# A change to a kernel

A Trainium2 kernel in Tile for eight cores. Each change is traced through the code before it is run; then its result is given, and at the end why.

## The inputs

From the reference program:

~~~python
D_MODEL = 1024
BATCH = 1
SEQ = 512
DEPTH = 2
GRID_W = 64
CTX_LEN = 256
N_MIXERS = 2
N_SSD_LAYERS = (DEPTH + 1) // 2
N_POOL_LAYERS = DEPTH // 2
EPS = 1e-6
SSD_D_INNER = 2 * D_MODEL
SSD_HEAD_DIM = 64
SSD_HEADS = SSD_D_INNER // SSD_HEAD_DIM
SSD_GROUPS = 8
SSD_HPG = SSD_HEADS // SSD_GROUPS
SSD_STATE = 128
SSD_CONV = 5
SSD_CHUNK = 128
SSD_BC_DIM = SSD_GROUPS * SSD_STATE
SSD_CONV_DIM = SSD_D_INNER + 2 * SSD_BC_DIM
SSD_IN_DIM = SSD_D_INNER + SSD_CONV_DIM + 2 * SSD_HEADS
POOL_WINDOWS = (2, 4, 8, 16)
POOL_GROUPS = len(POOL_WINDOWS)
POOL_GROUP_DIM = D_MODEL // POOL_GROUPS
PEER_HEADS = 8
PEER_NKEYS = 128
PEER_EXPERTS = PEER_NKEYS * PEER_NKEYS
PEER_DKEY = 256
PEER_HALF = PEER_DKEY // 2
PEER_TOPK = 16
PEER_BLOCK = 128
kernel_name = 'hybrid_ssd_pool_peer_dit'
~~~

The reference program's inputs, by name, type and shape, before any split over the cores:

~~~text
x: bfloat16 [1, 512, 1024]
c: bfloat16 [1, 1024]
ctx: bfloat16 [1, 256, 1024]
c_ctx: bfloat16 [1024]
mod_w: bfloat16 [2, 1024, 6144]
mod_b: bfloat16 [2, 6144]
norm_w: bfloat16 [2, 2, 1024]
ssd_in_w: bfloat16 [1, 1024, 6208]
ssd_conv_w: bfloat16 [1, 5, 4096]
ssd_conv_b: bfloat16 [1, 4096]
ssd_dt_bias: bfloat16 [1, 2, 32]
ssd_a_log: bfloat16 [1, 2, 32]
ssd_d: bfloat16 [1, 32]
ssd_norm_w: bfloat16 [1, 2048]
ssd_out_w: bfloat16 [1, 2048, 1024]
pool_w: bfloat16 [1, 4, 256, 256]
pool_scale: bfloat16 [1, 1024]
peer_q_w: bfloat16 [2, 1024, 2048]
peer_keys: bfloat16 [2, 8, 2, 128, 128]
peer_u: bfloat16 [2, 16384, 1024]
peer_v: bfloat16 [2, 16384, 1024]
final_norm_w: bfloat16 [1024]
~~~

## The kernel

This version passes the check below. Parts that the changes do not touch are left out, as marked.

~~~python
import numpy as np
import ml_dtypes
import concourse.bass as bass
from concourse import mybir
from contextlib import ExitStack
BF = mybir.dt.bfloat16
F32 = mybir.dt.float32
U32 = mybir.dt.uint32
I32 = mybir.dt.int32
AF = mybir.ActivationFunctionType
OP = mybir.AluOpType
AX = mybir.AxisListType
RG = [list(range(8))]
EPS = 1e-6
ds = bass.ds
NPB = ml_dtypes.bfloat16
RECTS = ((0, 1, 16), (1, 2, 8), (2, 4, 5), (4, 8, 3), (8, 16, 1))
NC = 54
def input_shard_spec():
    a = ("core_a", "core_b", "hbm")
    return {
        "peer_u": (None, a, None),
# ... lines 23 to 34 left out
def _consts():
# ... lines 36 to 48 left out
    iot = np.tile(np.repeat(127.0 - np.arange(128, dtype=np.float32), 16)[None], (128, 1))
    rank = np.tile(np.repeat(15.0 - np.arange(16, dtype=np.float32), 16)[None], (128, 1))
# ... lines 51 to 56 left out
    ci = np.tile(np.array(codes, np.int32)[None], (128, 1))
# ... lines 58 to 61 left out
        def win(n):
            m = np.zeros((n, n), np.float32)
            for t in range(n):
                a, b = max(t - lo, 0), min(t + hi + 1, n)
                m[t, a:b] = 1.0 / (b - a)
            return m
# ... lines 68 to 75 left out
def _body(tc, ins, outs, dbg=None):
    nc = tc.nc
    V, S, G, T, SY = nc.vector, nc.scalar, nc.gpsimd, nc.tensor, nc.sync
    if dbg is None:
        def _nodbg(*a):
            pass
# ... lines 82 to 96 left out
    with cp as cpool, wp as wpool, pp as psum:
        def mm_ps(shape=(128, 512), dt=F32, tag="mm", bufs=4):
            return psum.tile(list(shape), dt, name=tag, tag=tag, bufs=bufs)
        def tp_ps(shape, dt=BF):
            return psum.tile(list(shape), dt, name="tp", tag="tp", bufs=2)
        def sm_ps(shape, dt=F32):
            return psum.tile(list(shape), dt, name="sm", tag="sm", bufs=2)
        cb = cpool.tile([128, 256], BF, name="cb")
        identb = cb[:, 0:128]
        onesb = cb[:, 128:256]
        io = cpool.tile([128, 2304], BF, name="io")
        iot = io[:, 0:2048].rearrange("p (n t) -> p n t", t=16)
        rank = io[:, 2048:2304].rearrange("p (a k) -> p a k", k=16)
        ci = cpool.tile([128, 128 + NC], I32, name="ci")
        vc = cpool.tile([128, 128], F32, name="vc")
        vc2 = cpool.tile([128, 42], F32, name="vc2")
        selid = cpool.tile([128, 64], BF, name="selid")
        idf = cpool.tile([128, 128], F32, name="idf")
        epst = cpool.tile([128, 2], F32, name="epst")
        V.memset(epst[:], EPS)
        mall0 = cpool.tile([128, 8, 32], F32, name="mall0")
        m0v = cpool.tile([128, 16, 2], F32, name="m0v")
        mrs = cpool.tile([128, 80], F32, name="mrs")
        xT = cpool.tile([128, 8, 64], F32, name="xT")
        gsn = cpool.tile([128, 2, 8], F32, name="gsn")
        def nw(l, n):
            return vc[:, (l * 2 + n) * 8:(l * 2 + n) * 8 + 8]
        def mcol(l, c):
            o = l * 48 + c * 8 - 16
            return mrs[:, o:o + 8]
        def rsqrt(pool, ap, scale, shape, tg):
            m_ = pool.tile(shape, F32, name="rq_m" + tg)
            S.activation(m_[:], ap, AF.Ln, bias=epst[0:shape[0], 0:1], scale=scale)
            rq[0] = S.activation(m_[:], m_[:], AF.Exp, scale=-0.5)
            return m_
        def table(after=None, name="natural_log_exp_and_others"):
            t_ = S.preload_act_table_set(name)
            if after is not None:
                tc.add_manual_dep(t_.ins, after.ins.name, nosync, reason="after the last use of the other table")
        UT = wpool.tile([128, 8, 2048], BF, name="UT")
        QW = wpool.tile([128, 2, 8, 256], BF, name="QW")
        KT = wpool.tile([128, 4, 128], BF, name="KT")
        NU = 12
# ... lines 140 to 144 left out
        def keep_warm(n, after, ps=None):
            w_ps = ps or mm_ps()
            for i in range(n):
                w_ = T.matmul(w_ps[:], lhsT=QW[:, 0, 0, 0:128], rhs=QW[:, 0, 0:2, :].rearrange("p a b -> p (a b)"), start=True, stop=True)
                if i == 0:
                    tc.add_manual_dep(w_.ins, after.ins.name, nosync, reason="fills a wait")
        W = {}
        nosync = mybir.DependencyInfo(mybir.DependencyClass.NoSync, mybir.DependencyReason.DATA)
        def load_v(l, gate):
            VW = W["pool"].tile([128, 16, 1024], BF, name="VW", tag="VW")
            W["V"] = VW
            vv = ins["peer_v"][l].rearrange("(e p) d -> p e d", p=128)
            V.tensor_copy(VW[0:1, :, 0:1].rearrange("p (a b) c -> p a (b c)", b=2)[:, :, 0:1], gate.unsqueeze(1).to_broadcast([1, 8, 1]))
            for j in range(8):
                d = (sdma if j else SY.dma_start)(out=VW[:, j * 2:(j + 1) * 2, :], in_=vv[:, j * 2:(j + 1) * 2, :])
                if j == 0:
                    behind[0] = d
        def sdma(**kw):
            d = SY.dma_start(**kw)
            tc.add_manual_dep(d.ins, behind[0].ins.name, nosync, reason="queued behind the exchange")
            return d
        def un_tile():
            return wpool.tile([128, 1024], BF, name="un", bufs=NU)
        def load_qk():
            kn = un_tile()
            sdma(out=kn[:, 0:512].rearrange("p (a c) -> p a c", a=4), in_=ins["peer_keys"].rearrange("l h k n c -> n (l h k) c"))
            kp = tp_ps([128, 4, 128])
            for i in range(4):
                T.transpose(kp[:, i, :], kn[:, i * 128:(i + 1) * 128], identb)
            S.copy(KT[:], kp[:])
            sdma(out=selid[:], in_=sd_d[ds(pid, 1), :, :].rearrange("o p t -> (o p) t"))
            qv = ins["peer_q_w"].rearrange("l (k p) n -> l p k n", p=128)
            for l in range(2):
                sdma(out=QW[:, l], in_=qv[l])
        def load_u(l, es, after=None, evs=(None, None)):
            uv = ins["peer_u"][l].rearrange("(e p) d -> p e d", p=128)
            for e in es:
                un = un_tile()
                sdma(out=un[:], in_=uv[:, e, :])
                up = mm_ps((128, 8, 128), BF) if e % 2 else tp_ps([128, 8, 128])
                for k in range(8):
                    t_ = T.transpose(up[:, k, :], un[:, k * 128:(k + 1) * 128], identb)
                    if k == 0 and after is not None:
                        tc.add_manual_dep(t_.ins, after.ins.name, nosync, reason="fills the gaps of the critical path")
                last_t[0] = t_
                act = e % 5 in (1, 4)
                c_ = (S.copy if act else V.tensor_copy)(UT[:, :, e * 128:(e + 1) * 128], up[:])
                if evs[act] is not None:
                    tc.add_manual_dep(c_.ins, evs[act].ins.name, nosync, reason="the critical path goes first")
        def tok_rstd(pool, src, n):
            sq = pool.tile([128, 8, 48], BF, name="sqg", tag="gs_", bufs=3)
            S.activation(sq[:, :, 0:n], src, AF.Square)
            ss = sm_ps([64, 1])
            for k in range(8):
                T.matmul(ss[0:n, :], lhsT=sq[:, k, 0:n], rhs=onesb[:, 0:1], start=(k == 0), stop=(k == 7))
            return rsqrt(pool, ss[0:n, :], 1.0 / 1024, [n, 1], "t%d" % n)
        def gathered(pool, src, n, name):
            if n * 8 <= 128:
                dst = pool.tile([n * 8, 1024], BF, name=name, tag="gs_", bufs=3)
                o_, pat = dst[:], "R p f -> S (R p) f"
            else:
                dst = pool.tile([n, 8, 1024], BF, name=name, tag="gra")
                o_, pat = dst[:], "R p f -> S p R f"
            with tc.collective(replica_groups=RG, shared_outs=[o_], sems=1) as cc:
                inc = cc.remote_dma_broadcast_einops(o_, src, remote_sem=cc.sems[0], repeat=pat)
                cc.wait_inc(cc.sems[0], inc, acquire=[o_])
            return dst
        def rms_mod(l, pool, shift_c, fill):
            sq = pool.tile([128, 8, 64], BF, name="sq")
            for h in range(2):
                S.activation(sq[:, h * 4:h * 4 + 4], xT[:, h * 4:h * 4 + 4], AF.Square)
            gs = gsn[:, l]
            xg = pool.tile([128, 8, 64], F32, name="xg")
            for h in range(2):
                hs = slice(h * 4, h * 4 + 4)
                G.tensor_tensor(out=xg[:, hs], in0=xT[:, hs], in1=gs[:, hs].unsqueeze(2).to_broadcast([128, 4, 64]), op=OP.mult)
            ss = sm_ps([128, 64])
            for k in range(8):
                s_mm = T.matmul(ss[:], lhsT=onesb, rhs=sq[:, k, :], start=(k == 0), stop=(k == 7))
            rstd = rsqrt(pool, ss[:], 1.0 / 1024, [128, 64], "a")
            if l:
                load_u(1, range(8, 11), after=anchor[0], evs=(lastx[0], rq[0]))
            rb = rstd[:].unsqueeze(1).to_broadcast([128, 4, 64])
            hb = pool.tile([128, 2, 4, 64], BF, name="hb")
            for h in range(2):
                hs = slice(h * 4, h * 4 + 4)
                V.tensor_tensor(out=xg[:, hs], in0=xg[:, hs], in1=rb, op=OP.mult)
                hb_i = V.tensor_tensor(out=hb[:, h], in0=xg[:, hs], in1=mcol(l, shift_c)[:, hs].unsqueeze(2).to_broadcast([128, 4, 64]), op=OP.add)
            if l == 0:
                load_u(0, range(6, 11), after=anchor[0], evs=(hb_i, rq[0]))
            fill(s_mm, (hb_i, rq[0]))
            if l:
                keep_warm(6, last_t[0])
            return hb
        with tc.sbuf_pool(name="ssd", bufs=1) as sp:
            cf = sp.tile([128, 528], F32, name="cf")
            identf, trif, ntrif, onesf = (cf[:, i * 128:(i + 1) * 128] for i in range(4))
            cb2 = sp.tile([128, 256], BF, name="cb2")
            mask2 = (cb2[:, 0:128], cb2[:, 128:256])
            ow = sp.tile([128, 2, 1024], BF, name="ow")
            hvr = sp.tile([1, 20], BF, name="hvr")
            dl = sp.tile([128, 8, 128], BF, name="dl")
            dr = sp.tile([128, 2, 4, 128], BF, name="dr")
            ee = sp.tile([128, 8, 512], BF, name="ee")
            dgd = sp.tile([128, 2, 128], BF, name="dgd")
            mw1 = sp.tile([128, 10240], BF, name="mw1")
            dts = sp.tile([128, 6, 8], F32, name="dts")
            dtw = sp.tile([128, 6, 8], F32, name="dtw")
            wu = sp.tile([128, 3, 6, 8], F32, name="wu")
            u2 = sp.tile([128, 8, 4], F32, name="u2")
            cx = sp.tile([128, 4, 512], BF, name="cx")
            cctx = sp.tile([128, 3, 256], BF, name="cctx")
            sz = sp.tile([128, 2, 512], BF, name="sz")
            xo = sp.tile([64, 1024], BF, name="xo")
            with tc.sbuf_pool(name="ssdb", bufs=1) as sb:
                iw = sb.tile([128, 8, 512], BF, name="iw")
                iwz = sp.tile([128, 8, 256], BF, name="iwz")
                iwd = sb.tile([128, 8, 64], BF, name="iwd")
                wv = ins["ssd_in_w"][0].rearrange("(k p) n -> p k n", p=128)
                hT = sp.tile([128, 8, 768], BF, name="hT")
                with tc.sbuf_pool(name="ssda", bufs=1) as sa:
                    xin = sa.tile([128, 6, 1024], BF, name="xin")
                    mw = sa.tile([128, 2048], BF, name="mw")
                    crow = sa.tile([128, 2], BF, name="crow")
                    vrow = sa.tile([128, 128], BF, name="vrow")
                    vrow2 = sa.tile([24, 128], BF, name="vrow2")
                    vrow3 = sp.tile([18, 128], BF, name="vrow3")
# ... lines 272 to 292 left out
                    ssq = sb.tile([128, 6], F32, name="ssq")
                    sqs = []
                    def sumsq(t):
                        sqd = sa.tile([128, 1024], BF, name="sqd", bufs=2)
                        if t not in (1, 4):
                            S.activation(sqd[:], xin[:, t], AF.Square, accum_out=ssq[:, t:t + 1])
                        else:
                            sq_i = V.scalar_tensor_tensor(out=sqd[:], in0=xin[:, t], scalar=1.0, in1=xin[:, t],
                                                   op0=OP.mult, op1=OP.mult, accum_out=ssq[:, t:t + 1])
                            sqs.append(sq_i)
                    for t in range(4):
                        sumsq(t)
                    scb = sp.tile([128, 2], BF, name="scb")
                    th_c = sa.tile([128, 2], F32, name="th_c")
                    S.activation(th_c[:], crow[:], AF.Exp, scale=-1.0)
                    V.tensor_scalar(th_c[:], th_c[:], 1.0, None, OP.add)
                    V.reciprocal(out=th_c[:], in_=th_c[:])
                    V.tensor_tensor(out=scb[:], in0=th_c[:], in1=crow[:], op=OP.mult)
                    warm_ps = mm_ps()
                    for i in range(3):
                        w_mm = T.matmul(warm_ps[:], lhsT=mw[:, 0:128], rhs=mw[:, 256:768], start=True, stop=True)
                    me = sp.tile([128, 16, 2], F32, name="me")
# ... lines 315 to 318 left out
                    tc.add_manual_dep(sqs[0].ins, me_i.ins.name, nosync, reason="order of arrival")
# ... lines 320 to 332 left out
                    mr_i = V.tensor_reduce(out=m0v[:].rearrange("p f v -> p (f v)"), in_=mall0[:].rearrange("p r f -> p f r"), axis=AX.X, op=OP.add)
                    V.tensor_tensor(out=m0v[:], in0=m0v[:], in1=vc[:, 32:48].unsqueeze(2).to_broadcast([128, 16, 2]), op=OP.add)
                    gsx = sb.tile([128, 2, 8], F32, name="gsx")
                    for v in range(2):
                        gsx_i = V.scalar_tensor_tensor(out=gsx[:, v], in0=m0v[:, 8:16, v], scalar=1.0, in1=nw(0, 0), op0=OP.add, op1=OP.mult)
                    dg = sa.tile([128, 6, 128], BF, name="dg")
                    def normalizers(a, b):
                        rsx = rsqrt(sb, ssq[:, a:b], 1.0 / 1024, [128, b - a], "x%d" % a)
                        for t in range(a, b):
                            dg_i = V.tensor_scalar(dg[:, t], identb, rsx[:, t - a:t - a + 1], None, OP.mult)
                            if True:
                                tc.add_manual_dep(dg_i.ins, gsx_i.ins.name, nosync, reason="order of arrival")
                    normalizers(0, 4)
                    iwdt = sb.tile([128, 8, 2, 4], BF, name="iwdt")
                    first = lambda i_: tc.add_manual_dep(i_.ins, mr_i.ins.name, nosync, reason="Pool waits for the exchange first")
# ... lines 348 to 362 left out
                    def warm(n):
                        for i in range(n):
                            w_ = T.matmul(warm_ps[:], lhsT=mw[:, 0:128], rhs=mw[:, 256:768], start=True, stop=True)
                            if i == 0:
                                tc.add_manual_dep(w_.ins, me_mm.ins.name, nosync, reason="after the modulation vectors")
                    warm(7)
                    vt2 = sm_ps([128, 24], BF)
                    T.transpose(vt2[:], vrow2[:], identb[0:24, 0:24])
                    V.tensor_copy(vc2[:, 0:24], vt2[:])
                    warm(4)
                    dp1, dp2 = mm_ps(), mm_ps()
                    hps = {}
                    dtp = mm_ps([128, 6, 8])
                    for k in range(13):
                        kc, kd, ke, kl = k - 4, k - 5, k - 2, k - 3
                        if 0 <= ke < 8:
                            T.matmul(dp1[:], lhsT=iw[:, ke, 256:384], rhs=hT[:, ke, 0:512], start=(ke == 0), stop=(ke == 7))
                        if k < 8:
                            for k2 in (0, 1, 2) if k == 0 else (k + 2,) if k < 6 else ():
                                hps[k2] = hp = mm_ps() if k2 == 2 else tp_ps([128, 512], F32)
                                for t in range(4):
                                    T.matmul(hp[:, t * 128:(t + 1) * 128], lhsT=xin[:, t, k2 * 128:(k2 + 1) * 128], rhs=dg[:, t, :], start=True, stop=True)
# ... lines 385 to 391 left out
                            else:
                                S.activation(hT[:, k, 0:512], hp[:], AF.Identity, bias=m0v[:, k, 0:1], scale=gsx[:, 0, k:k + 1])
                        if k == 2:
                            for t in (4, 5):
                                sumsq(t)
                            tc.add_manual_dep(sqs[1].ins, ev_i.ins.name, nosync, reason="order of arrival")
# ... lines 398 to 424 left out
                    hv = sp.tile([128, 18], F32, name="hv")
# ... lines 426 to 432 left out
                diag = sb.tile([128, 20, 128], BF, name="diag")
                for m in (2, 3, 0, 1):
                    dia_i = G.tensor_tensor(out=diag[:, m * 5:m * 5 + 5], in0=identb.unsqueeze(1).to_broadcast([128, 5, 128]),
                                    in1=(vc2[:, 4 + m:14:2] if m < 2 else vc2[:, 12 + m:24:2]).unsqueeze(2).to_broadcast([128, 5, 128]), op=OP.mult)
                    tc.add_manual_dep(dia_i.ins, iwdt_i.ins.name, nosync, reason="dt goes first")
                px = sb.tile([128, 4, 516], BF, name="px")
                pc = sb.tile([128, 3, 260], BF, name="pc")
# ... lines 440 to 447 left out
                def proj(m, ctxp=True):
                    p1 = mm_ps() if m else p0
                    for k in range(8 if m else 0):
                        T.matmul(p1[:], lhsT=iw[:, k, m * 128:(m + 1) * 128], rhs=hT[:, k, 0:512], start=(k == 0), stop=(k == 7))
                    S.copy(px[:, m, 2:514], p1[:])
                    if ctxp:
                        proj_ctx(m)
                def proj_ctx(m):
                    p2 = mm_ps()
                    for k in range(8):
                        T.matmul(p2[:, 0:256], lhsT=iw[:, k, m * 128:(m + 1) * 128], rhs=hT[:, k, 512:768], start=(k == 0), stop=(k == 7))
                    S.copy(pc[:, m, 2:258], p2[:, 0:256])
                def conv(m, on_ctx):
                    p3 = mm_ps()
                    n = 256 if on_ctx else 512
                    for k in range(5):
                        T.matmul(p3[:, 0:n], lhsT=diag[:, m * 5 + k, :], rhs=pc[:, m, k:k + n] if on_ctx else px[:, m, k:k + n],
                                 start=(k == 0), stop=(k == 4))
                    def silu():
                        S.activation(cctx[:, m, :] if on_ctx else cx[:, m, :], p3[:, 0:n], AF.Silu, bias=vc2[:, m:m + 1])
                    return silu
                e1 = sb.tile([128, 6, 8], F32, name="e1")
                ae = sb.tile([128, 8], F32, name="ae")
# ... lines 471 to 475 left out
                av = sb.tile([128, 6, 8], F32, name="av")
                V.scalar_tensor_tensor(out=av[:], in0=dts[:], scalar=-1.0, in1=ae[:].unsqueeze(1).to_broadcast([128, 6, 8]),
                                       op0=OP.mult, op1=OP.mult)
                lnd = sb.tile([128, 4, 8], F32, name="lnd")
# ... lines 480 to 483 left out
                mt = sd.tile([128, 4, 512], BF, name="mt")
                sin = sd.tile([128, 2, 4, 256], BF, name="sin")
                td = sd.tile([128, 2, 4, 256], BF, name="td")
                state = [None]
                def step(i):
# ... lines 489 to 496 left out
                    if i:
                        st = sd.tile([128, 512], F32, name="st", bufs=2)
# ... lines 499 to 508 left out
                def off(i):
                    o_ = mm_ps()
                    for d in range(2):
                        c = 3 - i if d else i
                        T.matmul(o_[:, d * 256:(d + 1) * 256], lhsT=cx[:, 3, c * 128:(c + 1) * 128], rhs=sin[:, d, c, :], start=True, stop=True)
                    V.tensor_tensor(out=td[:].rearrange("p d c q -> p (d c) q")[:, i:8 - i:7 - 2 * i, :].rearrange("p d (h q) -> p d h q", h=4),
                                    in0=o_[:].rearrange("p (d h q) -> p d h q", d=2, h=4),
                                    in1=u2[:, i:8 - i:7 - 2 * i, :].unsqueeze(3).to_broadcast([128, 2, 4, 64]), op=OP.mult)
                def gate(m, ks):
                    if ks[0] == 0:
                        zps[m] = mm_ps()
                    for k in ks:
                        T.matmul(zps[m][:], lhsT=iwz[:, k, m * 128:(m + 1) * 128], rhs=hT[:, k, 0:512], start=(k == 0), stop=(k == 7))
                def gate_out(m):
                    th = sp.tile([128, 512], F32, name="th", bufs=2)
                    S.activation(th[:], zps[m][:], AF.Tanh, scale=0.5)
                    G.tensor_scalar(th[:], th[:], 0.5, 0.5, OP.mult, OP.add)
                    V.tensor_tensor(out=sz[:, m, :], in0=zps[m][:], in1=th[:], op=OP.mult)
                zps = {}
                xw = sd.tile([128, 6, 2, 256], BF, name="xw")
                xt = sp.tile([128, 6, 3, 128], BF, name="xt")
                def tokens(c, dirs, eng):
                    src = cx[:, :, c * 128:(c + 1) * 128] if c < 4 else cctx[:, :, (c - 4) * 128:(c - 3) * 128]
                    tpx = tp_ps([128, 3, 128])
                    for m in range(3):
                        T.transpose(tpx[:, m, :], src[:, m, :], identb)
                    S.copy(xt[:, c], tpx[:])
                    nd = len(dirs)
                    eng.tensor_tensor(out=xw[:, c, dirs[0]:dirs[0] + nd].rearrange("p d (h q) -> p d h q", h=4),
                                      in0=xt[:, c, 0:2, :].rearrange("p a b -> p (a b)").rearrange("p (h q) -> p h q", h=4).unsqueeze(1).to_broadcast([128, nd, 4, 64]),
                                      in1=dtw[:, c, dirs[0] * 4:dirs[0] * 4 + nd * 4].rearrange("p (d h) -> p d h", d=nd).unsqueeze(3).to_broadcast([128, nd, 4, 64]),
                                      op=OP.mult)
                def decay(i):
                    r = i // 2 + (i % 2) * 4
                    d_ps = mm_ps()
                    T.matmul(d_ps[:], lhsT=dl[:, r, :], rhs=dr[:, r // 4].rearrange("p c l -> p (c l)"), start=True, stop=False)
                    T.matmul(d_ps[:], lhsT=identb, rhs=mask2[r // 4].unsqueeze(1).to_broadcast([128, 4, 128]), start=False, stop=True)
                    S.activation(ee[:, r, :], d_ps[:], AF.Exp)
                    if i % 2:
                        h = i // 2
                        G.tensor_tensor(out=ee[:, h], in0=ee[:, h], in1=ee[:, 4 + h], op=OP.add)
# ... lines 550 to 558 left out
                csb = sb.tile([128, 3, 6, 8], F32, name="csb")
# ... lines 560 to 562 left out
                csr = sb.tile([128, 2, 2, 4, 4], F32, name="csr")
# ... lines 564 to 585 left out
                rem = sb.tile([32, 2, 128], F32, name="rem")
                hi2 = sb.tile([32, 2, 128], BF, name="hi2")
                csp = sb.tile([96, 2, 128], BF, name="csp")
# ... lines 589 to 623 left out
                gt = sp.tile([128, 512], BF, name="gt")
# ... lines 625 to 628 left out
                me1 = sp.tile([128, 80], F32, name="me1")
                V.tensor_copy(me1[:], m2_ps[:])
                mall1 = sp.tile([128, 8, 80], F32, name="mall1")
# ... lines 632 to 673 left out
                vb = sp.tile([128, 2, 512], BF, name="vb")
                vsq = sp.tile([128, 2, 512], BF, name="vsq")
# ... lines 676 to 686 left out
            with tc.sbuf_pool(name="ssdd", bufs=1, reuse_waits="tile") as sd:
                halves = (range(0, 4), range(4, 9))
                ys = [sd.tile([128, 8, len(h), 64], BF, name="ys%d" % h[0]) for h in halves]
                yr = sd.tile([128, 72, 64], BF, name="yr")
                yrs = [yr[:, 0:32].rearrange("p (r n) t -> p r n t", r=8), yr[:, 32:72].rearrange("p (r n) t -> p r n t", r=8)]
                with tc.collective(replica_groups=RG, shared_outs=[yr[:]], sems=2) as cc:
                    for i, h in enumerate(halves):
                        for n in h:
                            o_ps = mm_ps()
                            for j in range(2):
                                o_mm = T.matmul(o_ps[:], lhsT=onesb if n == 8 else ow[:, j, n * 128:(n + 1) * 128],
# ... lines 698 to 700 left out
                            if n == 8:
                                S.copy(yn, o3)
                            elif n % 2:
                                V.tensor_scalar(yn, o3, mcol(0, 2)[:, n:n + 1], None, OP.mult)
                            else:
                                S.activation(yn, o3, AF.Copy, scale=mcol(0, 2)[:, n:n + 1])
                        inc = cc.remote_dma_broadcast_einops(yrs[i].rearrange("p r n t -> p r (n t)"), ys[i][:].rearrange("p s n t -> p s (n t)"),
                                                             remote_sem=cc.sems[i], rearrange="R P S F -> S P R F")
                        cc.wait_inc(cc.sems[i], inc, acquire=[yrs[i]])
                reds = []
                for i in range(2):
                    red = mm_ps()
                    n = len(halves[i]) * 64
                    for R in range(8):
                        r_mm = anchor[0] = T.matmul(red[:, 0:n], lhsT=identb, rhs=yrs[i][:, R].rearrange("p n t -> p (n t)"), start=(R == 0), stop=(R == 7))
                    reds.append(red)
                rs = rsqrt(sd, reds[1][:, 256:320], 1.0 / 2048, [128, 64], "y")
                yo = sd.tile([128, 8, 64], F32, name="yo")
                for i in range(2):
                    hs = slice(i * 4, i * 4 + 4)
                    V.tensor_tensor(out=yo[:, hs], in0=reds[i][:, 0:256].rearrange("p (n t) -> p n t", n=4),
                                    in1=rs[:].unsqueeze(1).to_broadcast([128, 4, 64]), op=OP.mult)
                    V.tensor_tensor(out=xT[:, hs], in0=xT[:, hs], in1=yo[:, hs], op=OP.add)
                dbg("xa0", xT[:])
        load_u(0, range(0, 6), after=o_mm)
        load_qk()
        stk = ExitStack()
        W["pool"] = stk.enter_context(tc.sbuf_pool(name="vw", bufs=1))
        sdma(out=io[:], in_=io_d[:, :])
        sdma(out=ci[:], in_=ci_d[:, :])
        NP = 4
        TP = 64 // NP
        def peer(l, fill, fill2, tail):
            with tc.sbuf_pool(name="peer%d" % l, bufs=1) as sp:
                hb = rms_mod(l, sp, 3, fill)
                dbg("hh%d" % l, hb[:].rearrange("p h k t -> p (h k) t"))
                ha = sp.tile([128, 2, 8, 4, 64], BF, name="ha", tag="ha")
# ... lines 738 to 742 left out
                def hk(k):
                    return ha[:, k // 4, :, k % 4, :]
                load_v(l, ha[0:1, 1, 0, 0, 0:1])
                qT = sp.tile([128, 2, 512], BF, name="qT")
                qps = [mm_ps() for _ in range(2)]
                for h in range(2):
                    for half in range(2):
                        for k in range(h * 4, h * 4 + 4):
                            T.matmul(qps[half][:], lhsT=QW[:, l, k, half * 128:(half + 1) * 128], rhs=hk(k), start=(k == 0), stop=(k == 7))
                S.copy(qT[:, 0], qps[0][:])
                S.copy(qT[:, 1, 0:256], qps[1][:, 0:256])
                V.tensor_copy(qT[:, 1, 256:512], qps[1][:, 256:512])
                sc_ = sp.tile([128, 8, 128], F32, name="sc_")
                for half in range(2):
                    sps = mm_ps()
                    for tb in range(4):
                        T.matmul(sps[:, tb * 128:(tb + 1) * 128], lhsT=qT[:, half, tb * 128:(tb + 1) * 128], rhs=KT[:, l * 2 + half, :],
                                 start=True, stop=True)
                    V.scalar_tensor_tensor(out=sc_[:, half * 4:(half + 1) * 4, :].bitcast(I32),
                                           in0=sps[:].bitcast(I32).rearrange("p (a b) -> p a b", a=4), scalar=-128,
                                           in1=ci[:, 0:128].unsqueeze(1).to_broadcast([128, 4, 128]),
                                           op0=OP.bitwise_and, op1=OP.bitwise_or)
                tv = sp.tile([128, 8, 16], F32, name="tv")
                for s_ in range(8):
                    tmp = sp.tile([128, 128], F32, name="tmp", bufs=2)
# ... lines 768 to 770 left out
                tic = sp.tile([128, 8, 16], I32, name="tic")
                V.tensor_scalar(tic[:], tv[:].bitcast(I32), 127, None, OP.bitwise_and)
                ce = sp.tile([128, 8, 16, 16], BF, name="ce", tag="o2", bufs=2)
                with tc.high_priority():
                    S.copy(ce[:], tic[:].unsqueeze(3).to_broadcast([128, 8, 16, 16]))
                cand = sp.tile([128, 4, NC], F32, name="cand")
                o = 0
                for a0, a1, nb in RECTS:
                    n = (a1 - a0) * nb
                    V.tensor_tensor(out=cand[:, :, o:o + n].rearrange("p q (a b) -> p q a b", b=nb),
                                    in0=tv[:, 0:4, a0:a1].unsqueeze(3).to_broadcast([128, 4, a1 - a0, nb]),
                                    in1=tv[:, 4:8, 0:nb].unsqueeze(2).to_broadcast([128, 4, a1 - a0, nb]), op=OP.add)
                    o += n
                V.scalar_tensor_tensor(out=cand[:].bitcast(I32), in0=cand[:].bitcast(I32), scalar=-256,
                                       in1=ci[:, 128:128 + NC].unsqueeze(1).to_broadcast([128, 4, NC]),
                                       op0=OP.bitwise_and, op1=OP.bitwise_or)
                top = sp.tile([128, 4, 16], F32, name="top")
                for q in range(4):
                    tmp2 = sp.tile([128, NC], F32, name="tmp2", bufs=2)
# ... lines 790 to 792 left out
                pk = sp.tile([128, 4, 16, 3], BF, name="pk")
                ex = sp.tile([128, 4, 16], F32, name="ex")
# ... lines 795 to 797 left out
                pa = sp.tile([128, 2, 64], I32, name="pa")
# ... lines 799 to 801 left out
                pab = sp.tile([128, 8, 16], BF, name="pab")
                V.tensor_copy(pab[:], pa[:].rearrange("p w (q k) -> p (w q) k", k=16))
                eq = sp.tile([128, 8, 16, 16], BF, name="eq", tag="o1", bufs=2)
                V.tensor_tensor(out=eq[:], in0=pab[:].unsqueeze(2).to_broadcast([128, 8, 16, 16]),
                                in1=rank.unsqueeze(1).to_broadcast([128, 8, 16, 16]), op=OP.is_equal)
                V.tensor_tensor(out=eq[:], in0=eq[:], in1=ce[:], op=OP.mult)
                for m in (8, 4, 2):
# ... lines 809 to 812 left out
                zz = sp.tile([128, 4], F32, name="zz")
                V.tensor_reduce(out=zz[:], in_=ex[:], axis=AX.X, op=OP.add)
                V.reciprocal(out=zz[:], in_=zz[:])
                V.tensor_tensor(out=pk[:, :, :, 2], in0=ex[:], in1=zz[:].unsqueeze(2).to_broadcast([128, 4, 16]), op=OP.mult)
                pks = sp.tile([128, 8, 48], BF, name="pks")
                pr = sp.tile([128, 8, 48], BF, name="pr")
                V.tensor_copy(pks[:].rearrange("p (q d) f -> p q d f", d=2),
                              pk[:].rearrange("p q k w -> p q (k w)").unsqueeze(2).to_broadcast([128, 4, 2, 48]))
                with tc.collective(replica_groups=RG, shared_outs=[pr[:]], sems=1) as cc:
                    (rv,) = cc.sems
# ... lines 823 to 827 left out
                tk = sp.tile([128, 3, 64], BF, name="tk")
# ... lines 829 to 835 left out
                gra = sp.tile([128, NP, 8, 16, TP], BF, name="gra", tag="gra")
                grs = [gra[:, i] for i in range(NP)]
                with tc.collective(replica_groups=RG, shared_outs=[gra[:]], sems=NP) as cc:
                    g_mms = {}
                    for tb in range(NP):
                        o1 = sp.tile([128, 128, 16], BF, name="o1", bufs=2)
                        o2 = sp.tile([128, 128, 16], BF, name="o2", bufs=2)
                        tkc = lambda w: tk[:, w, tb * 16:(tb + 1) * 16].unsqueeze(1).to_broadcast([128, 128, 16])
                        o2_i = V.tensor_tensor(out=o2[:], in0=iot, in1=tkc(1), op=OP.is_equal)
                        if tb:
                            tc.add_manual_dep(o2_i.ins, o1_i.ins.name, nosync, reason="in order")
                        q_i = V.tensor_tensor(out=o1[:], in0=iot, in1=tkc(0), op=OP.is_equal)
                        if tb:
                            tc.add_manual_dep(q_i.ins, o1_i.ins.name, nosync, reason="in order")
                        o1_i = V.tensor_tensor(out=o1[:], in0=o1[:], in1=tkc(2), op=OP.mult)
                        gs = sp.tile([128, 128, TP], BF, name="gs_", bufs=3)
                        for i4 in range(4):
                            gp = tp_ps([128, 512], F32)
                            for i in range(4):
                                g_mm = T.matmul(gp[:, i * 128:(i + 1) * 128], lhsT=o2[:, :, i4 * 4 + i], rhs=o1[:, :, i4 * 4 + i], start=True, stop=True)
                                g_mms.setdefault(tb, g_mm)
                            S.copy(gs[:, :, i4 * 4:i4 * 4 + 4], gp[:].rearrange("p (t i) -> p i t", t=4))
                        inc = cc.remote_dma_broadcast_einops(grs[tb].rearrange("p r a t -> p r (a t)"),
                                                             gs[:].rearrange("p (s a) t -> p s (a t)", s=8),
                                                             remote_sem=cc.sems[tb], rearrange="R P S F -> S P R F")
                        cc.wait_inc(cc.sems[tb], inc, acquire=[grs[tb]])
                ga = sp.tile([128, 16, 512], BF, name="ga")
                fills = {(9, 7): g_mms[0], (11, 1): g_mms[1]}
                for e in range(16):
                    ap_ = mm_ps()
                    for k in range(8):
                        a_mm = T.matmul(ap_[:], lhsT=UT[:, k, e * 128:(e + 1) * 128], rhs=hk(k), start=(k == 0), stop=(k == 7))
                        if e == 8 and k == 0:
                            tc.add_manual_dep(a_mm.ins, tk_mm.ins.name, nosync, reason="PE takes the selections first")
                        if (e, k) in fills:
                            tc.add_manual_dep(fills[e, k].ins, a_mm.ins.name, nosync, reason="fills a wait")
# ... lines 872 to 874 left out
                pdb = sp.tile([128, 8, 64], F32, name="pdb") if dbg.__name__ != "_nodbg" else None
                y_gap = {}
                ya = sp.tile([128, NP, 8, 8, TP], BF, name="ya", tag="ha")
                yrs = [ya[:, i] for i in range(NP)]
                ysps = {}
                def y_gates(tb):
                    tsl = slice(tb * TP, (tb + 1) * TP)
                    for e0, e1 in ((0, 8), (8, 16)) if tb else ((0, 8), (8, 14), (14, 16)):
                        es = slice(e0, e1)
                        y_gap["g"] = V.tensor_tensor(out=gav[:, es, :, tsl], in0=gav[:, es, :, tsl],
                                        in1=grs[tb].rearrange("p r a t -> p a r t")[:, es], op=OP.mult)
                    ysps[tb] = sp.tile([128, 8, 8, TP], BF, name="ysp", bufs=2)
                def y_half(tb, n0, between=None):
                    yp = mm_ps()
                    for n in range(4):
                        for e in range(16):
                            y_mm = T.matmul(yp[:, n * 128:(n + 1) * 128], lhsT=W["V"][:, e, (n0 + n) * 128:(n0 + n + 1) * 128],
                                            rhs=gav[:, e, :, tb * TP:(tb + 1) * TP], start=(e == 0), stop=(e == 15))
                            if e == 0:
                                y_gap[n] = y_mm
                        if n == 0 and between is not None:
                            between()
                    yv = yp[:].rearrange("p (n s t) -> p n s t", n=4, s=8)
                    yo_ = ysps[tb][:].rearrange("p s n t -> p n s t")[:, n0:n0 + 4]
                    if tb == NP - 1:
                        gt_ = mcol(l, 5)[:, n0:n0 + 4]
                        y_ev[0] = V.tensor_tensor(out=yo_[:, 0:2], in0=yv[:, 0:2],
                                                  in1=gt_[:, 0:2].unsqueeze(2).unsqueeze(3).to_broadcast([128, 2, 8, TP]), op=OP.mult)
                        for n in (2, 3):
                            y_ev[1] = S.activation(yo_[:, n], yv[:, n], AF.Copy, scale=gt_[:, n:n + 1])
                    elif n0:
                        y_ev[0] = V.tensor_copy(yo_, yv)
                    else:
                        y_ev[1] = S.copy(yo_, yv)
                    y_ev[2] = y_mm
                def y_send(tbs):
                    with tc.collective(replica_groups=RG, shared_outs=[ya[:, tbs[0]:tbs[-1] + 1]], sems=len(tbs)) as cc:
                        for i, tb in enumerate(tbs):
                            if tb == 0:
                                y_gates(0)
                            if tb < NP - 1:
                                y_half(tb, 0)
                                y_gates(tb + 1)
                                y_half(tb, 4)
                                tc.add_manual_dep(y_ev[0].ins, y_gap["g"].ins.name, nosync, reason="the next part's gates go first")
                            inc = cc.remote_dma_broadcast_einops(yrs[tb].rearrange("p r n t -> p r (n t)"), ysps[tb][:].rearrange("p r n t -> p r (n t)"),
                                                                 remote_sem=cc.sems[i], rearrange="R P S F -> S P R F")
                            cc.wait_inc(cc.sems[i], inc, acquire=[yrs[tb]])
                def reduce_parts(tbs):
                    for tb in tbs:
                        tsl = slice(tb * TP, (tb + 1) * TP)
                        red = sm_ps([128, 8 * TP])
                        last = tb == NP - 1
                        if last:
                            T.matmul(red[:].rearrange("p (n t) -> p n t", n=8), lhsT=idf[:], rhs=xT[:, :, tsl], start=True, stop=False)
                        for R in range(8):
                            red_mm = T.matmul(red[:], lhsT=identb, rhs=yrs[tb][:, R].rearrange("p n t -> p (n t)"), start=(R == 0 and not last), stop=(R == 7))
                        if last:
                            reds[0] = red[:].rearrange("p (n t) -> p n t", n=8)
                            continue
                        if pdb is not None:
                            V.tensor_copy(pdb[:, :, tsl], red[:].rearrange("p (n t) -> p n t", n=8))
                        yo = sp.tile([128, 8, TP], F32, name="yop", bufs=2)
                        V.tensor_tensor(out=yo[:], in0=red[:].rearrange("p (n t) -> p n t", n=8),
                                        in1=mcol(l, 5).unsqueeze(2).to_broadcast([128, 8, TP]), op=OP.mult)
                        V.tensor_tensor(out=xT[:, :, tsl], in0=xT[:, :, tsl], in1=yo[:], op=OP.add)
                    return red_mm
                y_ev = [None] * 3
                reds = [None]
                y_send((0, 1, 2))
                y_half(3, 0)
                r_mm = reduce_parts((0, 1, 2))
                t_mm = []
                y_half(3, 4, between=lambda: t_mm.append(tail(0, slice(0, 3 * TP), 3 * TP, sp, xT[:, :, 0:3 * TP])))
                tc.add_manual_dep(y_gap[0].ins, r_mm.ins.name, nosync, reason="the reductions split the last part")
                tc.add_manual_dep(y_gap[2].ins, t_mm[0].ins.name, nosync, reason="and the group's tokens")
                y_send((3,))
                fill2(y_ev[2], (y_ev[0], y_ev[1]))
                r_mm = reduce_parts((3,))
                keep_warm(3, r_mm, None if l else tp_ps([128, 512], F32))
                tail(1, slice(3 * TP, 64), TP, sp, reds[0])
                if pdb is not None:
                    dbg("p%d" % l, pdb[:])
                dbg("xb%d" % l, xT[:])
        ptw = W["pool"].tile([64, 4, 8, 64], BF, name="ptw")
        pt2 = W["pool"].tile([128, 4, 64], BF, name="pt2")
        pw = W["pool"].tile([128, 4, 2, 256], BF, name="pw")
        W["ptw"], W["pw"] = ptw, pw
        gsp = W["pool"].tile([128, 8], F32, name="gsp")
        gm = W["pool"].tile([128, 8], F32, name="gm")
        zalls = []
        yos = {}
        def pooled(part, sp):
            pps = mm_ps()
            for k in range(8):
                for R in range(1 if part else 8):
                    lhsT, rhs = (zalls[1], pt2[:, k // 2, :]) if part else (zalls[0][:, R], ptw[0:48, k // 2, R, :])
                    p_mm = T.matmul(pps[:, k * 64:(k + 1) * 64], lhsT=lhsT[:, k * 128:(k + 1) * 128], rhs=rhs, start=(R == 0), stop=(part == 1 or R == 7))
            yos[part] = sp.tile([128, 8, 64], F32, name="yoq", tag="o1", bufs=2)
            for h in range(2):
                hs = slice(h * 4, h * 4 + 4)
                V.tensor_tensor(out=yos[part][:, hs], in0=pps[:, h * 256:(h + 1) * 256].rearrange("p (k t) -> p k t", k=4),
                                in1=gm[:, hs].unsqueeze(2).to_broadcast([128, 4, 64]), op=OP.mult)
                if part:
                    add_pooled(1, h)
            return p_mm
        def add_pooled(part, h):
            hs = slice(h * 4, h * 4 + 4)
            lastx[0] = V.tensor_tensor(out=xT[:, hs], in0=xT[:, hs], in1=yos[part][:, hs], op=OP.add)
        def pool_tokens(grp, tsl, n, sp, src):
            if grp == 1:
                pooled(0, sp)
            if grp == 0:
                V.scalar_tensor_tensor(out=gsp[:], in0=mcol(1, 1), scalar=1.0, in1=nw(1, 0), op0=OP.add, op1=OP.mult)
                V.tensor_tensor(out=gm[:], in0=mcol(1, 2), in1=vc2[:, 34:42], op=OP.mult)
            xg = sp.tile([128, 8, 48], BF, name="xgg", tag="o2", bufs=2)
            V.tensor_tensor(out=xg[:, :, 0:n], in0=src, in1=gsp[:].unsqueeze(2).to_broadcast([128, 8, n]), op=OP.mult)
            rt = tok_rstd(sp, src, n)
            if grp == 1:
                V.tensor_copy(xT[:, :, tsl], src)
                for h in range(2):
                    add_pooled(0, h)
            z = sp.tile([48, 1024], BF, name="z", tag="o1", bufs=2)
            for h in range(2):
                zp = mm_ps([64, 512])
                for g in range(2):
                    for a in range(2):
                        k = (h * 2 + g) * 2 + a
                        anchor[0] = T.matmul(zp[0:n, g * 256:(g + 1) * 256], lhsT=xg[:, k, 0:n], rhs=pw[:, h * 2 + g, a, :], start=(a == 0), stop=(a == 1))
                if h:
                    V.tensor_scalar(z[0:n, 512:1024], zp[0:n, :], rt[:], None, OP.mult)
                else:
                    S.activation(z[0:n, 0:512], zp[0:n, :], AF.Copy, scale=rt[:])
            zalls.append(gathered(sp, z[0:n], n, "zall%d" % grp))
            if grp == 0:
                return anchor[0]
            load_u(1, range(4, 8), after=anchor[0])
            p_mm = pooled(1, sp)
            anchor[0] = p_mm
            dbg("xa1", xT[:])
        peer(0, fill=lambda mm, evs: load_u(0, range(11, 16), after=mm, evs=evs), fill2=lambda mm, evs: load_u(1, range(0, 4), after=mm, evs=evs),
             tail=pool_tokens)
        def final_tokens(grp, tsl, n, sp, src):
            xg = sp.tile([128, 8, 48], BF, name="xgg", tag="o2", bufs=2)
            V.tensor_tensor(out=xg[:, :, 0:n], in0=src, in1=vc2[:, 26:34].unsqueeze(2).to_broadcast([128, 8, n]), op=OP.mult)
            rt = tok_rstd(sp, src, n)
            fo = sp.tile([48, 1024], BF, name="fo", tag="o1", bufs=2)
            for h in range(2):
                fp = tp_ps([64, 512])
                for k in range(4):
                    f_mm = T.transpose(fp[0:n, k * 128:(k + 1) * 128], xg[:, h * 4 + k, 0:n], identb)
                if h:
                    S.activation(fo[0:n, 512:1024], fp[0:n, :], AF.Copy, scale=rt[:])
                else:
                    V.tensor_scalar(fo[0:n, 0:512], fp[0:n, :], rt[:], None, OP.mult)
            fa = gathered(sp, fo[0:n], n, "fa%d" % grp)
            ov = outs[0][0].rearrange("(r t) c -> r t c", t=64)[:, tsl, :]
            if n * 8 <= 128:
                SY.dma_start(out=ov, in_=fa[:])
            else:
                SY.dma_start(out=ov.rearrange("r t c -> t r c"), in_=fa[:])
            return f_mm
        peer(1, fill=lambda mm, evs: load_u(1, range(11, 16), after=mm, evs=evs), fill2=lambda mm, evs: keep_warm(8, mm), tail=final_tokens)
        stk.close()
def kernel(tc, ins, outs):
    _body(tc, ins, outs)
~~~

## The check

Each version is built for the chip and then run in the instruction-level simulator with its race detector on. The run must end, and the outputs must be finite and agree with the reference within bounds. A version can fail by a data race, a semaphore race, a deadlock, NaN or inf, wrong values, a read of memory that it has not written, or a refusal by the build. The simulator fills memory that was never written with NaN and refuses most reads of bytes that still belong to an earlier tile. Tile gives a tile its slot at its first write; tiles of one tag take their slots in the order in which the code first writes them, while other ready work may be reordered; a deadlock over slots is found when the kernel is built.

## Change 1, to the kernel above

~~~diff
--- before.py
+++ after.py
@@ -885,27 +885,33 @@
                                         in1=grs[tb].rearrange("p r a t -> p a r t")[:, es], op=OP.mult)
                     ysps[tb] = sp.tile([128, 8, 8, TP], BF, name="ysp", bufs=2)
                 def y_half(tb, n0, between=None):
-                    yp = mm_ps()
+                    last = tb == NP - 1
+                    yps = [mm_ps()]
+                    yo_ = ysps[tb][:].rearrange("p s n t -> p n s t")[:, n0:n0 + 4]
+                    yv = lambda p: p[:].rearrange("p (n s t) -> p n s t", n=4, s=8)
                     for n in range(4):
+                        if last and n == 3:
+                            yps.append(mm_ps())
                         for e in range(16):
-                            y_mm = T.matmul(yp[:, n * 128:(n + 1) * 128], lhsT=W["V"][:, e, (n0 + n) * 128:(n0 + n + 1) * 128],
+                            y_mm = T.matmul(yps[-1][:, n * 128:(n + 1) * 128], lhsT=W["V"][:, e, (n0 + n) * 128:(n0 + n + 1) * 128],
                                             rhs=gav[:, e, :, tb * TP:(tb + 1) * TP], start=(e == 0), stop=(e == 15))
                             if e == 0:
                                 y_gap[n] = y_mm
                         if n == 0 and between is not None:
                             between()
-                    yv = yp[:].rearrange("p (n s t) -> p n s t", n=4, s=8)
-                    yo_ = ysps[tb][:].rearrange("p s n t -> p n s t")[:, n0:n0 + 4]
-                    if tb == NP - 1:
+                    if last:
                         gt_ = mcol(l, 5)[:, n0:n0 + 4]
-                        y_ev[0] = V.tensor_tensor(out=yo_[:, 0:2], in0=yv[:, 0:2],
-                                                  in1=gt_[:, 0:2].unsqueeze(2).unsqueeze(3).to_broadcast([128, 2, 8, TP]), op=OP.mult)
-                        for n in (2, 3):
-                            y_ev[1] = S.activation(yo_[:, n], yv[:, n], AF.Copy, scale=gt_[:, n:n + 1])
+                        for n in range(3):
+                            if n0 == 0:
+                                y_ev[1] = S.activation(yo_[:, n], yv(yps[0])[:, n], AF.Copy, scale=gt_[:, n:n + 1])
+                        for a, b in ((0, 3), (3, 4)):
+                            if n0 or a:
+                                y_ev[0] = V.tensor_tensor(out=yo_[:, a:b], in0=yv(yps[a // 3])[:, a:b],
+                                                          in1=gt_[:, a:b].unsqueeze(2).unsqueeze(3).to_broadcast([128, b - a, 8, TP]), op=OP.mult)
                     elif n0:
-                        y_ev[0] = V.tensor_copy(yo_, yv)
+                        y_ev[0] = V.tensor_copy(yo_, yv(yps[0]))
                     else:
-                        y_ev[1] = S.copy(yo_, yv)
+                        y_ev[1] = S.copy(yo_, yv(yps[0]))
                     y_ev[2] = y_mm
                 def y_send(tbs):
                     with tc.collective(replica_groups=RG, shared_outs=[ya[:, tbs[0]:tbs[-1] + 1]], sems=len(tbs)) as cc:
@@ -987,9 +993,9 @@
             if grp == 0:
                 V.scalar_tensor_tensor(out=gsp[:], in0=mcol(1, 1), scalar=1.0, in1=nw(1, 0), op0=OP.add, op1=OP.mult)
                 V.tensor_tensor(out=gm[:], in0=mcol(1, 2), in1=vc2[:, 34:42], op=OP.mult)
+            rt = tok_rstd(sp, src, n)
             xg = sp.tile([128, 8, 48], BF, name="xgg", tag="o2", bufs=2)
             V.tensor_tensor(out=xg[:, :, 0:n], in0=src, in1=gsp[:].unsqueeze(2).to_broadcast([128, 8, n]), op=OP.mult)
-            rt = tok_rstd(sp, src, n)
             if grp == 1:
                 V.tensor_copy(xT[:, :, tsl], src)
                 for h in range(2):
@@ -1015,9 +1021,9 @@
         peer(0, fill=lambda mm, evs: load_u(0, range(11, 16), after=mm, evs=evs), fill2=lambda mm, evs: load_u(1, range(0, 4), after=mm, evs=evs),
              tail=pool_tokens)
         def final_tokens(grp, tsl, n, sp, src):
+            rt = tok_rstd(sp, src, n)
             xg = sp.tile([128, 8, 48], BF, name="xgg", tag="o2", bufs=2)
             V.tensor_tensor(out=xg[:, :, 0:n], in0=src, in1=vc2[:, 26:34].unsqueeze(2).to_broadcast([128, 8, n]), op=OP.mult)
-            rt = tok_rstd(sp, src, n)
             fo = sp.tile([48, 1024], BF, name="fo", tag="o1", bufs=2)
             for h in range(2):
                 fp = tp_ps([64, 512])
~~~

### Trace

1. The hunks in order.
- `y_half`: `yp` becomes the list `yps`. For `tb == NP - 1` (3), a second `mm_ps()` tile takes column block n=3. `yo_` is formed earlier and `yv` becomes a lambda. Evacuation is redivided: ScalarE takes blocks 0..2 when n0=0, VectorE takes block 3, and VectorE takes everything when n0=4. Tag `mm`, 4 slots, is touched.
- `pool_tokens`: `tok_rstd` moves before `xg`. Tags `gs_`, `sm` and `o2` are touched.
- `final_tokens`: the same move.

2. Does every PSUM block that is read have a writer under that name? For tb=3 the loop runs n=0,1,2 into `yps[-1]`, which is then `yps[0]`, at columns 0:128, 128:256 and 256:384. At n=3 the append comes before the matmuls, so `yps[-1]` is `yps[1]`, columns 384:512. The readers use `yv(yps[0])[:, n]` for n=0..2, or `yv(yps[a // 3])[:, a:b]`. For (0,3), 0//3=0 gives `yps[0]`, blocks 0..2; for (3,4), 3//3=1 gives `yps[1]`, block 3. Columns 0:384 of the second tile and 384:512 of the first are never written and never read. For tb=0,1,2 the list keeps one tile, all four blocks go into it, and `yv(yps[0])` reads all four. This closes without a NaN source.

3. Is all of `ysp` for part 3 written before the send? n0=0: ScalarE writes n=0,1,2; `if n0 or a` skips (0,3) and runs (3,4), writing n=3. n0=4: the ScalarE body is skipped, `n0` is true, and VectorE writes (0,3) and (3,4), which are output blocks 4..6 and 7. All 8 blocks are covered once. The gate slice is `mcol(l, 5)[:, n0:n0 + 4]`, matching each block. Taking `yo_` before any write is only a view: `ysps[3]` was set by `y_gates(3)` during part 2 of `y_send((0, 1, 2))`, before `y_half(3, 0)`.

4. Are the new operands legal? The VectorE input is [128,3,8,16] or [128,1,8,16] in PSUM, with one PSUM tensor input; the other input is the gate column in SBUF broadcast to the same shape. The output is `yo_[:, a:b]`, with steps 16 (n), 128 (s) and 1 (t), all within the partition. The Trainium skill allows VectorE at most one tensor input from PSUM, and this has one. The ScalarE form with a [128,1] scale keeps its former form. Output is bf16 to SBUF, so the 4-byte PSUM write rule does not arise.

5. Can the accumulation flags in the split banks damage a sum? Each block runs start at e=0 and stop at e=15 before the next begins, so a later start in the same bank clears bits only after the earlier sum is complete. Block 3 alone starts its own bank. The Trainium skill's PSUM page says `first_mm` clears bits and not data, so blocks 0..2 keep their finished values.

6. Does the extra `mm` tile make a slot cycle? Four slots. For l=0 the first writes run: A0 (half 0, blocks 0..2), A1 (block 3), B0 (half 4), then `between()` runs `pool_tokens(0)` with Z0 and Z1 from `zp = mm_ps([64, 512])`, then B1 at n=3.
- Taking the four slots as A0, A1, B0, Z0, Z1 needs one release, such as A0's. That needs three ScalarE copies, which depend only on A0's matmuls and on `mrs`.
- B1 needs one more, such as A1. Its release needs one VectorE multiply, which depends only on A1's matmuls.
- B0 stays held through the tail, since it is read after n=2; Z0 and Z1 do not need B0's release.

The number of tiles necessarily alive together is small: B0, Z0, Z1 and B1, with the Z tiles released by the copies to `z`. Those copies need `rt`, not B0 or B1. No cycle in the slots.

7. Do the manual edges close a cycle with that order? `y_gap[0]` is the first matmul of block 0 in the second half, and it follows `r_mm`, the reductions of parts 0..2. Those use `sm` tiles, `idf` not being involved, and wait on earlier sends. `y_gap[2]` follows `t_mm[0]`, the last `zp` matmul. `zp` needs `xg`, made from `xT` after those reductions. B1's first matmul is n=3, first written after Z1 by tag order. None of these producers reads half-4 results, so the edges point backward only.

8. Layer 1: `final_tokens` uses `tp_ps([64, 512])` rather than `mm`, so the order is A0, A1, B0, B1, then the `keep_warm(8, mm)` tile. The fifth waits for one of them, such as A0, which the ScalarE copies release. Closed.

9. Is `y_ev` still defined for `fill2`? After half 4, `y_ev[0]` is VectorE's block 7 write and `y_ev[1]` is no longer set in that call. It still holds the ScalarE activation of half 0, never None. In layer 0, `load_u(1, range(0, 4), evs=...)` hangs e=1's ScalarE copy on that earlier instruction and the others on VectorE's. The edge is `nosync` and affects order only; `up` data dependences come from Tile. Odd e uses `mm` after B1, with A0 and A1 free by then. No fault.

10. Can splitting create a PSUM conflict? ScalarE reading `yps[0]` while TensorE writes `yps[1]` touches two live tiles, hence two banks, as `mm` tiles of [128,512] fp32 fill 2 KiB each. Within one tile Tile orders engine pairs. In half 0, ScalarE and VectorE read different banks.

11. Moved `tok_rstd`. Group 0 reads `xT[:, :, 0:48]` in SBUF; both users only read. Group 1 reads `reds[0]`, an `sm` tile, while `ss` takes the other of the two `sm` slots. Earlier `sm` tiles are released by the reductions of parts 0..2 and by the Ln of group 0, so two suffice: `red` and `ss`. `ss` needs only `sq`, and `red` is released after Square, `xg` and, in layer 0, `V.tensor_copy(xT[:, :, tsl], src)`, none of which needs a third slot. ScalarE Square and VectorE's `xg` reading the same bank are two readers on one bank; Tile serializes any same-bank pair of two engines within a tensor, now in the other order.

12. Does the move alter a tag's first-write order? `sqg` is on `gs_` and `xgg` on `o2`, different tags; on `gs_`, `gathered` follows `sqg` as before, and on `o1`, `yoq` and `z` keep their order. `rt` is still bound before its uses in `z` and `fo`. `gsp` is computed before `xg` in group 0, as required.

13. Weighing. No fault was met. The riskiest new access is the VectorE read of block 3 from `yps[1]` together with the extra `mm` slot; `yv(yps[a // 3])[:, a:b]` closes the read and A1's independent release closes the slot. The left-out lines (`_consts`, `step`) do not bear on these places. The residual risk is a schedule-dependent slot problem around `between()`. The forecast is a pass.

Verdict before the run: it passes the check (chance of passing: 90 in 100).

### Result

The version passed the check.

## Why change 1 passed

A near version deadlocked:

~~~text
concourse.bass_interp.DeadlockException: Deadlock detected!
Core 0, ins I-2450, InstTensorTensor from kernel.py::999 deadlocked waiting for instruction I-2452, InstActivation from kernel.py::196 to start in instruction I-2450
Core 0, ins I-2452, InstActivation from kernel.py::196 deadlocked waiting for instruction I-2450, InstTensorTensor from kernel.py::999 to complete in instruction I-2452
Core 0, ins I-2454, InstMatmult from kernel.py::201 deadlocked waiting for instruction I-2452, InstActivation from kernel.py::196 to complete in instruction I-2454
[cut]
~~~

From that version to this one:

~~~diff
--- before.py
+++ after.py
@@ -192,9 +192,7 @@
                 if evs[act] is not None:
                     tc.add_manual_dep(c_.ins, evs[act].ins.name, nosync, reason="the critical path goes first")
-        def tok_rstd(pool, src, n, after=None):
+        def tok_rstd(pool, src, n):
             sq = pool.tile([128, 8, 48], BF, name="sqg", tag="gs_", bufs=3)
-            sq_i = S.activation(sq[:, :, 0:n], src, AF.Square)
-            if after is not None:
-                tc.add_manual_dep(after.ins, sq_i.ins.name, nosync, reason="the norm takes longer")
+            S.activation(sq[:, :, 0:n], src, AF.Square)
             ss = sm_ps([64, 1])
             for k in range(8):
@@ -996,7 +994,7 @@
                 V.scalar_tensor_tensor(out=gsp[:], in0=mcol(1, 1), scalar=1.0, in1=nw(1, 0), op0=OP.add, op1=OP.mult)
                 V.tensor_tensor(out=gm[:], in0=mcol(1, 2), in1=vc2[:, 34:42], op=OP.mult)
+            rt = tok_rstd(sp, src, n)
             xg = sp.tile([128, 8, 48], BF, name="xgg", tag="o2", bufs=2)
-            xg_i = V.tensor_tensor(out=xg[:, :, 0:n], in0=src, in1=gsp[:].unsqueeze(2).to_broadcast([128, 8, n]), op=OP.mult)
-            rt = tok_rstd(sp, src, n, xg_i if grp else None)
+            V.tensor_tensor(out=xg[:, :, 0:n], in0=src, in1=gsp[:].unsqueeze(2).to_broadcast([128, 8, n]), op=OP.mult)
             if grp == 1:
                 V.tensor_copy(xT[:, :, tsl], src)
@@ -1024,7 +1022,7 @@
              tail=pool_tokens)
         def final_tokens(grp, tsl, n, sp, src):
+            rt = tok_rstd(sp, src, n)
             xg = sp.tile([128, 8, 48], BF, name="xgg", tag="o2", bufs=2)
-            xg_i = V.tensor_tensor(out=xg[:, :, 0:n], in0=src, in1=vc2[:, 26:34].unsqueeze(2).to_broadcast([128, 8, n]), op=OP.mult)
-            rt = tok_rstd(sp, src, n, xg_i if grp else None)
+            V.tensor_tensor(out=xg[:, :, 0:n], in0=src, in1=vc2[:, 26:34].unsqueeze(2).to_broadcast([128, 8, n]), op=OP.mult)
             fo = sp.tile([48, 1024], BF, name="fo", tag="o1", bufs=2)
             for h in range(2):
~~~

The easiest place to break is group 1 of `pool_tokens`. There `src` is `reds[0]`, a PSUM tile that ScalarE's `S.activation(sq[:, :, 0:n], src, AF.Square)` and VectorE's `xg` multiply both read. The Tile rule that decides the case is that two engines on one bank of a tensor are serialized, reads included. The order follows the code, as the message shows.

In the near version `xg_i` is traced first, so the Square must wait for it to complete. Yet `tc.add_manual_dep(after.ins, sq_i.ins.name, nosync, ...)` makes `xg_i` wait for the Square to start. The message names both halves: I-2450, the TensorTensor, waits for I-2452, the Activation, "to start", and I-2452 waits for I-2450 "to complete". I-2454, the matmul, only waits behind. This is group 1 of `pool_tokens`: line 999 is its `xg_i` multiply by the second hunk's count, `xg_i if grp else None` gives group 0 no edge, and group 0 reads `xT` in SBUF.

In this version `rt = tok_rstd(sp, src, n)` stands before the multiply. Code order itself puts the Square first, and the backward edge is gone, so only one direction remains. `final_tokens` has the same shape; its own deadlock is not run. The `y_half` split is sound too: each block of `yps` that is read was written in that tile.

On a chip. No chip run of this version is shown, and a pass in the simulator leaves that open.

The trace in hindsight. Step 11 decided it: it names the two readers of one bank and says Tile serializes them "now in the other order". The last step ranked `yps[1]` and the `mm` slot higher, while the near failure lay at step 11's place.

Step 6 is loose in "the four slots as A0, A1, B0, Z0, Z1": that is five tiles for four slots, which is why its conclusion, that one such as A0 must be released, holds. It is false in "depend only on A0's matmuls and on `mrs`", and likewise for A1's multiply. Both write `ysps[3]`, whose tag `ysp` has `bufs=2`, so they also wait until part 1's send has read its tile. That send does not need part 3, so no cycle follows. Step 9's "with A0 and A1 free by then" does not fit step 6, where Z1 can take A0's slot and B1 can take A1's; the `mm` tiles of e=1 and e=3 can use the slots that the copies to `z` free.

The pass settles the slot doubt around `between()`, since a deadlock over slots is found when the kernel is built. Step 13 names only `_consts` and `step` among the left-out lines; the code that first writes `gav` and `mrs` is left out too, but the change does not touch it.

To carry over. When a manual edge is added or two instructions are swapped, and both touch one PSUM tile from different engines, check that the edge agrees with the code order Tile already enforces on that bank. An edge the other way makes a cycle even between two reads.
